# A change to a kernel

A Trainium2 kernel in raw Bass. Each change is traced through the code before it is run; then its result is given, and at the end why.

## The inputs

From the reference program:

~~~python
D_MODEL = 1024
BATCH = 1
SEQ = 1024
DEPTH = 2
HEAD_DIM = 64
N_HEADS = D_MODEL // HEAD_DIM
N_HEADS_A = N_HEADS // 2
N_HEADS_B = N_HEADS - N_HEADS_A
N_HEADS_C = N_HEADS
IDX_HEADS = 16
IDX_DIM = 64
TOPK_MAX = 256
DIL_PATTERNS = ((128, 1), (512, 4), (2048, 16))
Q_BLOCK = 128
D_FF = 2816
CONV_WIDTH = 3
P_DIM = 256
ROPE_THETA = 10000.0
EPS = 1e-6
N_EVEN = (DEPTH + 1) // 2
N_ODD = DEPTH // 2
EVEN_SPLITS = (N_HEADS_A * HEAD_DIM,) * 3 + (N_HEADS_A,) + (N_HEADS_B * HEAD_DIM,) * 3 + (IDX_HEADS * IDX_DIM, IDX_DIM, IDX_HEADS)
WIN_EVEN = int(sum(EVEN_SPLITS))
WIN_ODD = 3 * N_HEADS_C * HEAD_DIM
kernel_name = "fox_dsa_dilated_hybrid_trunk"
_drawn_inputs = setup_inputs
def setup_inputs(seed: int = 0) -> dict:
    key = jax.random.key(seed)
    ks = jax.random.split(key, 24)
    f32 = jnp.float32
    nrm = lambda k, shape, sc: jax.random.normal(k, shape, f32) * sc
    gain = lambda k, shape: 1.0 + 0.05 * jax.random.normal(k, shape, f32)
    return {
        "x": nrm(ks[0], (BATCH, SEQ, D_MODEL), 1.0),
        "p": nrm(ks[1], (DEPTH, BATCH, SEQ, P_DIM), 1.0),
        "norm_mix": gain(ks[2], (DEPTH, D_MODEL)),
        "w_in_even": nrm(ks[3], (N_EVEN, D_MODEL, WIN_EVEN), D_MODEL ** -0.5),
        "b_forget": 3.0 + 0.5 * jax.random.normal(ks[4], (N_EVEN, N_HEADS_A), f32),
        "q_norm_a": gain(ks[5], (N_EVEN, HEAD_DIM)),
        "k_norm_a": gain(ks[6], (N_EVEN, HEAD_DIM)),
        "q_norm_b": gain(ks[7], (N_EVEN, HEAD_DIM)),
        "k_norm_b": gain(ks[8], (N_EVEN, HEAD_DIM)),
        "w_in_odd": nrm(ks[9], (N_ODD, D_MODEL, WIN_ODD), D_MODEL ** -0.5),
        "q_norm_c": gain(ks[10], (N_ODD, HEAD_DIM)),
        "k_norm_c": gain(ks[11], (N_ODD, HEAD_DIM)),
        "w_out": nrm(ks[12], (DEPTH, D_MODEL, D_MODEL), 0.5 * D_MODEL ** -0.5),
        "norm_ffn": gain(ks[13], (DEPTH, D_MODEL)),
        "w_gate": nrm(ks[14], (DEPTH, D_MODEL, D_FF), D_MODEL ** -0.5),
        "w_up": nrm(ks[15], (DEPTH, D_MODEL, D_FF), D_MODEL ** -0.5),
        "conv_w": nrm(ks[16], (DEPTH, CONV_WIDTH, D_FF), CONV_WIDTH ** -0.5),
        "conv_b": nrm(ks[17], (DEPTH, D_FF), 0.02),
        "w_down": nrm(ks[18], (DEPTH, D_FF, D_MODEL), 0.5 * D_FF ** -0.5),
        "norm_ple": gain(ks[19], (DEPTH, D_MODEL)),
        "w_ple_gate": nrm(ks[20], (DEPTH, D_MODEL, D_MODEL), D_MODEL ** -0.5),
        "w_ple_proj": nrm(ks[21], (DEPTH, P_DIM, D_MODEL), 0.5 * P_DIM ** -0.5),
    }
def setup_inputs(seed=0):
    import zlib
    import numpy as np
    out = dict(_drawn_inputs(seed))
    spreads = {}
    factors = {'norm_mix': 4.154,
     'q_norm_a': 8.0,
     'k_norm_a': 8.0,
     'q_norm_b': 8.0,
     'k_norm_b': 8.0,
     'q_norm_c': 8.0,
     'k_norm_c': 8.0,
     'conv_b': 6.852,
     'norm_ple': 8.0}
    for name, (base, spread) in spreads.items():
        noise = np.random.default_rng([zlib.crc32(name.encode()), seed]).standard_normal(out[name].shape)
        drawn = base * np.exp(spread * noise) if base else spread * noise
        out[name] = __import__('jax').numpy.asarray(drawn.astype(out[name].dtype))
    for name, factor in factors.items():
        out[name] = (out[name] * factor).astype(out[name].dtype)
    return out
~~~

## The kernel

This version passes the check below. Parts that the changes do not touch are left out, as marked.

~~~python
from collections import namedtuple
from contextlib import ExitStack
import numpy as np
import concourse.bass as bass
from concourse import mybir
ALU = mybir.AluOpType
ACT = mybir.ActivationFunctionType
AX_X = mybir.AxisListType.X
F32 = mybir.dt.float32
F32R = mybir.dt.float32r
BF16 = mybir.dt.bfloat16
I32 = mybir.dt.int32
P = 128
D = 1024
SEQ = 1024
NT = SEQ // P
KD = D // P
HD = 64
FF = 2816
NFB = FF // P
# ... lines 21 to 27 left out
SCALE = HD ** -0.5
QA, KA, QB, KB_, QI = (512 * n for n in range(5))
# ... lines 30 to 35 stand in the diff
def host_tables():
    half = HD // 2
# ... lines 38 to 48 left out
    square = np.stack([np.eye(P), np.triu(np.ones((P, P))), np.ones((P, P)), fold]).astype(np.float32)
# ... lines 50 to 53 left out
def mm3(pe, out, a_hi, a_lo, b_hi, b_lo, start, stop):
    pe.matmul(out, a_hi, b_lo, start=start, stop=False)
    pe.matmul(out, a_lo, b_hi, start=False, stop=False)
# ... lines 57 to 62 stand in the diff
        self.ctx.__enter__()
# ... lines 64 to 70 stand in the diff
    def sem(self, name):
        self.used.append(self.nc.alloc_semaphore(f"{self.name}_{name}"))
        return self.used[-1]
    def block(self):
        return self.ctx.enter_context(self.nc.Block())
def recycle(nc):
# ... lines 77 to 142 stand in the diff
    kc = KD // CH
    TW = 96
    half = SEQ // 2
    HALF = HD // 2
    ident = square[:, 0, :]
    with Stage(nc, name) as st:
        raw = st.sb("raw", [P, 2, kc, 512])
        w_hi = st.sb("w_hi", [P, 2, KD, 512], F32R)
        w_lo = st.sb("w_lo", [P, 2, KD, 512], F32R)
# ... lines 152 to 154 left out
        feat = st.sb("feat", [P, SEQ])
        out = st.sb("out", [P, 2, 512])
# ... lines 157 to 163 stand in the diff
        stored = [st.sem(f"stored{b}") for b in range(2)]
        tail_hi, tail_lo, feat_done, feat_copied, tok_done, tok_copied = (
            st.sem(n) for n in ("tail_hi", "tail_lo", "feat_done", "feat_copied", "tok_done", "tok_copied"))
        hi_ready, lo_ready, filled, copied, turn_step, key_step = (
            st.sem(n) for n in ("hi_ready", "lo_ready", "filled", "copied", "turn_step", "key_step"))
        block = st.block()
        @block.sync
        def _(sp):
            def load(n):
                s, c = n // CH, n % CH
                if n >= 2:
                    sp.wait_ge(lo_ready, n - 1)
                sp.dma_start(raw[:, n % 2, :, :], strips[s][c * kc * P:(c + 1) * kc * P, :]
                             .rearrange("(k p) n -> p k n", p=P)).then_inc(raw_in[n % 2], 16)
# ... lines 178 to 211 left out
            def square(t):
                act.wait_ge(x_in[t], 16)
                feed.square(act, t)
# ... lines 215 to 247 left out
            def low(n):
                pool.wait_ge(hi_ready, n + 1)
                part = (slice(None), n // CH, slice(n % CH * kc, (n % CH + 1) * kc), slice(0, 512))
                pool.tensor_tensor(w_lo[part], raw[:, n % 2, :, :], w_hi[part].bitcast(F32), ALU.subtract).then_inc(lo_ready, 1)
# ... lines 252 to 265 left out
        def _(dve):
            halves = lambda z: z.rearrange("p (h i d) -> p h i d", i=2, d=HALF)
            def scale(t):
                dve.wait_ge(x_in[t], 16)
                feed.scale(dve, t)
# ... lines 271 to 291 left out
            for u in range(NT * S):
                s, t = u // NT, u % NT
                rotate(u)
                if s == 0 and t + 2 < NT:
                    if t + 3 < NT:
                        scale(t + 3)
                    feed.rest(dve, t + 2)
                if u == 6:
# ... lines 300 to 306 stand in the diff
            dve.tensor_tensor(part[:, :, 1, :], key[:, :, 0, :], angle[:, 1, :, :], ALU.mult).then_inc(key_step, 1)
            dve.wait_ge(key_step, 2)
            dve.tensor_tensor(key, key, angle[:, 0, :, :].unsqueeze(2).to_broadcast([P, NT, 2, HALF]), ALU.mult).then_inc(key_step, 1)
            dve.wait_ge(key_step, 3)
            dve.tensor_tensor(key[:, :, 0, :], key[:, :, 0, :], part[:, :, 0, :], ALU.add).then_inc(key_step, 1)
            dve.tensor_tensor(key[:, :, 1, :], key[:, :, 1, :], part[:, :, 1, :], ALU.subtract).then_inc(key_step, 1)
# ... lines 313 to 346 left out
def projection_stage(nc, name, x, gain, hi, lo, ident, strips, proj, vsplit, stats):
    S = len(strips)
    QK = S - 2
    CH = 4
    kc = KD // CH
    G = 512 // HD
    with Stage(nc, name) as st:
        raw = st.sb("raw", [P, 2, kc, 512])
        w_hi = st.sb("w_hi", [P, 2, KD, 512], F32R)
        w_lo = st.sb("w_lo", [P, 2, KD, 512], F32R)
        out = st.sb("out", [P, 2, 512])
        vout = st.sb("vout", [P, 2, G, 2, HD], F32R)
        sq = st.sb("sq", [P, 512])
# ... lines 360 to 366 stand in the diff
        hi_ready, lo_ready, filled, copied, rounded, rest_done, squared, summed, rstd_step = (
            st.sem(n) for n in ("hi_ready", "lo_ready", "filled", "copied", "rounded", "rest_done", "squared", "summed", "rstd_step"))
# ... lines 369 to 371 left out
        def _(sp):
            def load(n):
                s, c = n // CH, n % CH
                if n >= 2:
                    sp.wait_ge(lo_ready, n - 1)
                sp.dma_start(raw[:, n % 2, :, :], strips[s][c * kc * P:(c + 1) * kc * P, :]
                             .rearrange("(k p) n -> p k n", p=P)).then_inc(raw_in[n % 2], 16)
# ... lines 379 to 438 left out
            def low(n):
                s, c = n // CH, n % CH
                pool.wait_ge(hi_ready, n + 1)
                part = (slice(None), s % 2, slice(c * kc, (c + 1) * kc), slice(0, 512))
                pool.tensor_tensor(w_lo[part], raw[:, n % 2, :, :], w_hi[part].bitcast(F32), ALU.subtract).then_inc(lo_ready, 1)
# ... lines 444 to 491 left out
        def _(pe):
            feed.turn(pe, 0)
            feed.turn(pe, 1)
            for u in range(NT * S):
# ... lines 496 to 503 left out
                for k in range(KD):
                    if t == 0 and k % kc == 0:
                        pe.wait_ge(lo_ready, CH * s + k // kc + 1)
                    mm = mm3(pe, acc[:, u % 4, :], hi[:, k, t * P:(t + 1) * P], lo[:, k, t * P:(t + 1) * P],
                             w_hi[:, s % 2, k, :], w_lo[:, s % 2, k, :], k == 0, k == KD - 1)
# ... lines 509 to 528 stand in the diff
            def load(n):
                s, c = n // CH, n % CH
                if n >= 2:
                    sp.wait_ge(lo_ready, n - 1)
                sp.dma_start(raw[:, n % 2, :, :], w[c * kc * P:(c + 1) * kc * P, s * 512:(s + 1) * 512]
                             .rearrange("(k p) n -> p k n", p=P)).then_inc(raw_in[n % 2], 16)
            for n in range(S * CH):
                load(n)
                if n and x_src is not None:
# ... lines 538 to 549 stand in the diff
                split(n)
            for t in range(2, NT):
# ... lines 552 to 564 stand in the diff
            feed.rest(dve, 1)
            for u in range(NT * S):
                s, t = u // NT, u % NT
                if s == 0 and t + 2 < NT:
                    feed.rest(dve, t + 2)
                if s == 0 and x_src is not None:
                    dve.wait_ge(x_in[t], 16)
# ... lines 572 to 577 stand in the diff
            feed.turn(pe, 1)
            for u in range(NT * S):
                s, t = u // NT, u % NT
                if u >= 4:
                    pe.wait_ge(added, u - 3)
                if s == 0:
                    feed.ready(pe, t)
                for k in range(KD):
# ... lines 586 to 595 stand in the diff
    CH = KA_ // 2
    SLOTS = 6
# ... lines 598 to 600 left out
    with Stage(nc, name) as st:
        hi = st.sb("hi", [P, KD, SLOTS * P], F32R)
        lo = st.sb("lo", [P, KD, SLOTS * P], F32R)
# ... lines 604 to 606 left out
        raw = st.sb("raw", [P, 2, 2, 512])
        w_hi = st.sb("w_hi", [P, 2, KA_, 512], F32R)
        w_lo = st.sb("w_lo", [P, 2, KA_, 512], F32R)
        sg = st.sb("sg", [P, 2, 512])
# ... lines 611 to 618 stand in the diff
            st.sem(n) for n in ("hi_ready", "lo_ready", "filled", "sig_done", "prod_done", "added", "p_turned", "p_rounded", "p_rested"))
        block = st.block()
        U = len(UNITS)
        @block.sync
        def _(sp):
            def load(n):
                s, c = n // CH, n % CH
                if n >= 2:
                    sp.wait_ge(lo_ready, n - 1)
                w, at = (w_gate, 2 * c) if c < KD // 2 else (w_proj, 2 * c - KD)
                sp.dma_start(raw[:, n % 2, :, :], w[at * P:(at + 2) * P, s * 512:(s + 1) * 512]
                             .rearrange("(k p) n -> p k n", p=P)).then_inc(raw_in[n % 2], 16)
# ... lines 631 to 683 left out
            def low(n):
                s, c = n // CH, n % CH
                pool.wait_ge(hi_ready, n + 1)
                part = w_hi[:, s, 2 * c:2 * c + 2, :]
                pool.tensor_tensor(w_lo[:, s, 2 * c:2 * c + 2, :], raw[:, n % 2, :, :], part.bitcast(F32), ALU.subtract).then_inc(lo_ready, 1)
# ... lines 689 to 808 left out
def attention_stage(nc, name, proj, vsplit, q_at, k_at, v_at, nh, rope, q_gain, k_gain, rstd, q_grp, k_grp,
# ... lines 810 to 812 left out
    ROWS, ITEMS = order.rows, order.items
# ... lines 814 to 822 left out
    AHEAD = [(g, i) for it in ITEMS for ahead, g, i in order.logits.get(it, ()) if ahead]
# ... lines 824 to 826 left out
        raw = st.sb("raw", [P, 2, 2, NT, HD])
        xn = st.sb("xn", [P, 2, NT, HD])
# ... lines 829 to 834 left out
            col = st.sb("col", [P, 2, NT])
# ... lines 836 to 859 left out
        raw_in = [st.sem(f"raw_in{b}") for b in range(2)]
        turned, rounded, drained = (st.sem(n) for n in ("turned", "rounded", "drained"))
# ... lines 862 to 887 left out
            def load(h, b):
                for i, at in enumerate((q_at, k_at)):
                    sp.dma_start(raw[:, b, i, :, :],
                                 proj[:, bass.ds(h * HD + at, HD)].rearrange("(t p) c -> p t c", p=P)).then_inc(raw_in[b], 16)
# ... lines 892 to 1110 left out
            def turn(item, b, bank):
                kind, half = item
                for k in range(4):
                    t = half * 4 + k
                    if kind == "c":
                        src = col[:, b, t:t + 1].to_broadcast([P, P])
                    else:
                        src = stage[:, b, "qk".index(kind), t, :, :].rearrange("p c d -> p (c d)")
                    mm = pe.transpose(ring[:, bank, k * P:(k + 1) * P], src, ident)
                mm.then_inc(turned, 1)
# ... lines 1121 to 1217 left out
NSEL = NT - TSEL
class FirstStrip:
    def __init__(self, st, w, mask, consts, b_forget):
        self.w, self.kc, self.consts = w, KD // 4, consts
        self.raw = st.sb("raw", [P, 4, self.kc, 512])
        self.w_hi = st.sb("w_hi", [P, KD, 512], F32R)
        self.w_lo = st.sb("w_lo", [P, KD, 512], F32R)
        self.mask = mask
        self.bias = st.sb("bias", [P, 1, 8])
        self.bits = st.sb("bits", [P, 31], I32)
        self.seen = st.sb("seen", [P, NT - TSEL])
        self.b_forget = b_forget
        self.raw_in = [st.sem(f"raw_in{c}") for c in range(4)]
        self.hi_ready, self.lo_ready, self.const_in = st.sem("hi_ready"), st.sem("lo_ready"), st.sem("const_in")
    def load_consts(self, sp):
        for dst, src in ((self.mask[:], self.consts["mask"]), (self.bits[:], self.consts["bits"]), (self.seen[:], self.consts["seen"]),
                         (self.bias[:, 0, :], self.b_forget.partition_broadcast(P))):
            sp.dma_start(dst, src).then_inc(self.const_in, 16)
    def load(self, sp, c):
        rows = slice(c * self.kc * P, (c + 1) * self.kc * P)
        sp.dma_start(self.raw[:, c, :, :], self.w[rows, :].rearrange("(k p) n -> p k n", p=P)).then_inc(self.raw_in[c], 16)
# ... lines 1239 to 1246 left out
        raw = st.sb("raw", [P, 2, NSEL, HD])
# ... lines 1248 to 1253 left out
        raw_in = [st.sem(f"raw_in{b}") for b in range(2)]
        dup_in, turned, hi_done, lo_done, s_done, relu_done, acc_done, zeroed, s_free = (
            st.sem(n) for n in ("dup_in", "turned", "hi_done", "lo_done", "s_done", "relu_done", "acc_done", "zeroed", "s_free"))
# ... lines 1257 to 1260 left out
        def heads(engine, body, closing=None):
# ... lines 1262 to 1270 left out
            def load(h, b):
                sp.dma_start(raw[:, b, :, :], proj[T0 * P:SEQ, bass.ds(h * HD + QI, HD)].rearrange("(t p) c -> p t c", p=P)).then_inc(raw_in[b], 16)
# ... lines 1273 to 1338 left out
            def turn(h, b, n):
                lo_t, hi_t = halves[n]
                if n == 0:
                    pe.wait_ge(raw_in[b], (h - b) * 8 + 16)
                pe.wait_ge(lo_done, h * 2 + (1 + n))
                pe.sem_inc(seen, 1)
                for k in range(lo_t, hi_t):
                    mm = pe.transpose(ps_t[0:HD, n, (k - lo_t) * P:(k - lo_t + 1) * P], raw[:, b, k, :], ident)
                mm.then_inc(turned, 1)
# ... lines 1348 to 1369 left out
def project_select_stage(nc, name, hi, lo, strips, proj, vsplit, room, stats, score, mask, tail, square, decay, first):
    S = len(strips)
    QK = S - 2
    G = 512 // HD
    NB = 4
    CH = 4
    kc = KD // CH
    NH = 8
    junk, above, eq = (room[:, n * SEQ:(n + 1) * SEQ] for n in range(3))
    hits = room[:, 0:SELW // 2].bitcast(BF16)
    with Stage(nc, name) as st:
        raw = first.raw
        w_hi = [first.w_hi, st.sb("w_hi", [P, KD, 512], F32R)]
        w_lo = [first.w_lo, st.sb("w_lo", [P, KD, 512], F32R)]
# ... lines 1384 to 1386 left out
        half = st.sb("half", [P, NT, G])
        f, a, lf, before = (st.sb(n, [P, NT, NH]) for n in ("f", "a", "lf", "before"))
# ... lines 1389 to 1393 left out
        ps_d = st.ps("d", [P, NT, NH])
        raw_in, hi_ready, lo_ready, const_in = first.raw_in, first.hi_ready, first.lo_ready, first.const_in
        stored = [st.sem(f"stored{b}") for b in range(2)]
        vstored = [st.sem(f"vstored{b}") for b in range(2)]
        filled, copied, taken, rest_done, rstd_step, half_ready = (
            st.sem(n) for n in ("filled", "copied", "taken", "rest_done", "rstd_step", "half_ready"))
# ... lines 1400 to 1412 left out
            def load(s, c):
                sp.wait_ge(lo_ready, CH * (s - 1) + c + 1)
                sp.dma_start(raw[:, c, :, :], strips[s][c * kc * P:(c + 1) * kc * P, :]
                             .rearrange("(k p) n -> p k n", p=P)).then_inc(raw_in[c], 16)
# ... lines 1417 to 1476 left out
            def low(s, b, c):
                pool.wait_ge(hi_ready, s * CH + (c + 1))
                part = (slice(None), slice(c * kc, (c + 1) * kc), slice(0, 512))
                pool.tensor_tensor(w_lo[b][part], raw[:, c, :, :], w_hi[b][part].bitcast(F32), ALU.subtract).then_inc(lo_ready, 1)
# ... lines 1481 to 1563 left out
        def _(pe):
            def body(s, b):
                if isinstance(s, int) and s == QK:
# ... lines 1567 to 1569 left out
                    pe.matmul(flat(ps_d), square[:, 2, :], flat(before), start=False, stop=True).then_inc(sums_done, 1)
                for t in range(NT):
                    pe.wait_ge(taken, NT * s + (t + 1))
                    for k in range(KD):
                        if t == 0 and k % kc == 0:
                            pe.wait_ge(lo_ready, s * CH + (k // kc + 1))
                        mm = mm3(pe, acc[:, t % NB, :], hi[:, k, t * P:(t + 1) * P], lo[:, k, t * P:(t + 1) * P],
                                 w_hi[b][:, k, :], w_lo[b][:, k, :], k == 0, k == KD - 1)
# ... lines 1578 to 1600 stand in the diff
        (gu_done, g_in, base_done, conv1, conv_done, gelu_done, prod_done, hi_done, lo_done, unit_free, down_done,
         added) = (st.sem(n) for n in ("gu_done", "g_in", "base_done", "conv1", "conv_done", "gelu_done", "prod_done",
                                       "hi_done", "lo_done", "unit_free", "down_done", "added"))
        block = st.block()
        @block.sync
        def _(sp):
            def load_gu(blk, b):
                for n, w in enumerate((w_gate, w_up)):
                    sp.dma_start(raw[n][:, b, :].rearrange("p (k n) -> p k n", n=P),
# ... lines 1610 to 1621 stand in the diff
                for b in range(2):
                    sp.wait_ge(w_lo_done, i * 6 + (2 * b + 2))
                    load_gu(2 * i + (b + 2), b)
                sp.wait_ge(w_lo_done, i * 6 + 6)
# ... lines 1626 to 1628 left out
        def _(act):
            def split_gu(grp, b):
                for n in range(2):
                    act.wait_ge(raw_in[n][b], grp * 16 + 16)
                    act.activation(w_hi[n][:, b, :], raw[n][:, b, :], ACT.Copy).then_inc(w_hi_done, 1)
# ... lines 1634 to 1656 left out
            def body(grp, last):
# ... lines 1658 to 1660 left out
                    if not last:
                        next_gu(grp, b)
# ... lines 1663 to 1684 stand in the diff
            next_gu(0, 0)
            for half in range(2):
# ... lines 1687 to 1694 left out
        def _(pool):
            def low(k):
# ... lines 1697 to 1710 stand in the diff
            def low(grp, k):
                n, b = (k % 2, k // 2) if k < 4 else (2, k - 4)
                dve.wait_ge(w_hi_done, grp * 6 + (k + 1))
                if isinstance(grp, int) and (grp, k) == (1, 0):
                    dve.wait_ge(w_lo_done, 6)
                dve.tensor_tensor(w_lo[n][:, b, :], raw[n][:, b, :], w_hi[n][:, b, :].bitcast(F32), ALU.subtract).then_inc(w_lo_done, 1)
# ... lines 1717 to 1740 left out
            def body(grp, last):
# ... lines 1742 to 1749 left out
                if not last:
                    for k in range(2, 6):
# ... lines 1752 to 1775 stand in the diff
            with dve.Fori(0, NG - 2) as i:
                body(i + 1, False)
            body(NG - 1, True)
        @block.tensor
        def _(pe):
            def body(grp):
                feeding = isinstance(grp, int)
                for b in range(2):
                    for half in range(2):
                        u = 4 * grp + (2 * b + half)
                        cols = slice(half * 512, half * 512 + 512)
# ... lines 1787 to 1794 stand in the diff
                                mm = mm3(pe, ps_gu[:, half, n, :], w_hi[n][:, b, k * P:(k + 1) * P], w_lo[n][:, b, k * P:(k + 1) * P],
# ... lines 1796 to 1804 stand in the diff
                        pe.wait_ge(lo_done, grp * 4 + 3)
                    if t == NT // 2:
                        pe.wait_ge(lo_done, grp * 4 + 4)
                    for n in range(2):
                        m = 2 * t + n
                        pe.wait_ge(added, grp * 16 + (m + 1))
                        for b in range(2):
                            mm = mm3(pe, ps_d[:, m % 4, :], a_hi[:, b, t * P:(t + 1) * P], a_lo[:, b, t * P:(t + 1) * P],
                                     w_hi[2][:, b, n * 512:(n + 1) * 512], w_lo[2][:, b, n * 512:(n + 1) * 512], b == 0, b == 1)
                        mm.then_inc(down_done, 1)
# ... lines 1815 to 1825 stand in the diff
def load_stage(nc, name, pairs):
    with Stage(nc, name) as st:
        moved = st.sem("moved")
        block = st.block()
        @block.sync
        def _(sp):
            for dst, src in pairs:
                sp.dma_start(dst, src).then_inc(moved, 16)
            sp.wait_ge(moved, 16 * len(pairs))
def trunk(nc, a, out):
# ... lines 1836 to 1838 left out
    Stage.used.clear()
    with Stage(nc, "k") as top:
        x = top.sb("x", [P, NT, D])
# ... lines 1842 to 1857 stand in the diff
                        lo = hs.sb("lo", [P, KD, SEQ], F32R)
                        w = a["w_in_even"][0]
                        index_projection_stage(nc, L + "qi", x, a["x"][0], square, a["c_square"].rearrange("s p c -> p s c"),
# ... lines 1861 to 1863 left out
                        with Stage(nc, L + "w") as ws:
                            first = FirstStrip(ws, w[:, HEADS_SRC[0]:HEADS_SRC[0] + 512], mask,
# ... lines 1866 to 1872 left out
                        hi = hs.sb("hi", [P, KD, SEQ], F32R)
                        lo = hs.sb("lo", [P, KD, SEQ], F32R)
# ... lines 1875 to 1878 left out
                with Stage(nc, L + "m") as ms:
                    merged = ms.sb("merged", [P, NT, D])
# ... lines 1881 to 1887 left out
                    else:
                        with Stage(nc, L + "att") as at:
                            sliding = at.sb("mask", [P, SEQ])
                            masks = [sliding[:, SEQ - (t + 1) * P:SEQ] for t in range(NT)]
                            attention_stage(nc, L + "dil", proj, vsplit, 0, 1024, 0, 16, a["c_rope"], a["q_norm_c"][0], a["k_norm_c"][0],
# ... lines 1893 to 1906 stand in the diff
            recycle(nc)
# ... lines 1908 to 1922 left out
~~~

## The check

Each version is built for the chip and then run in the instruction-level simulator with its race detector on. The run must end, and the outputs must be finite and agree with the reference within bounds. A version can fail by a data race, a semaphore race, a deadlock, NaN or inf, wrong values, a read of memory that it has not written, or a refusal by the build. The simulator fills memory that was never written with NaN and refuses most reads of bytes that still belong to an earlier tile. The race detector takes semaphore waits and drains, with what follows from them, as order. Queue order serves between TensorE's matmuls and transposes, except in the row-tile case below; on another engine it does not order a compute instruction's write after an earlier compute instruction's read, whatever the distance. It also counts as data races, when nothing orders them, two engines on one PSUM bank and 32-partition quadrant, reads included; two matmuls from different row tiles of one tiling mode into one bank and quadrant; and two Pool instructions in which different Q7 cores both read or both write the same 16 partitions, the cores being counted from each operand's start partition. A wait on an engine's compute instruction covers its earlier compute instructions. Most reads of SBUF or PSUM bytes last written under another tensor's name are refused, padding included.

## Change 1, to the kernel above

~~~diff
--- before.py
+++ after.py
@@ -30,6 +30,9 @@
 PROJW = 3072
 F_AT, KI_AT, WI_AT = 0, 8, 72
 TAILW = 88
+KB = 1024
+MERGED_AT, HI_AT, LO_AT, STRIP_AT = (32 * n * KB for n in range(4))
+EXTRA_AT, SMALL_AT = 160 * KB, 172 * KB
 INDEX_SRC = [3080, 3592]
 HEADS_SRC = [0, 512, 1544, 2056, 1024, 2568]
 ODD_VALUES = (4, 5)
@@ -57,6 +60,7 @@
     return pe.matmul(out, a_hi, b_hi, start=False, stop=stop)
 class Stage:
     used = []
+    zone = 0
     def __init__(self, nc, name):
         self.nc, self.name, self.ctx = nc, name, ExitStack()
     def __enter__(self):
@@ -64,7 +68,9 @@
         return self
     def __exit__(self, *a):
         return self.ctx.__exit__(*a)
-    def sb(self, name, shape, dt=F32):
+    def sb(self, name, shape, dt=F32, at=None):
+        if at is not None:
+            return self.nc.alloc_sbuf_tensor_at(f"{self.name}_{name}", shape, dt, offset=self.zone + at)
         return self.ctx.enter_context(self.nc.sbuf_tensor(f"{self.name}_{name}", shape, dt))
     def ps(self, name, shape, dt=F32):
         return self.ctx.enter_context(self.nc.psum_tensor(f"{self.name}_{name}", shape, dt))
@@ -77,66 +83,70 @@
     nc.clear_and_free_semaphores(list(Stage.used))
     Stage.used.clear()
     nc.all_engine_barrier()
+class Norm:
+    def __init__(self, st, xn, junk, gain):
+        self.xn, self.junk, self.g = xn, junk, gain
+        self.ss, self.half, self.rstd = (st.sb(n, [P, NT]) for n in ("ss", "mhalf", "rstd"))
 class Feed:
-    def __init__(self, st, src, hi, lo, banks, ident, gain=None, xn=None, junk=None, slots=NT):
-        self.src, self.hi, self.lo, self.banks, self.ident, self.gain, self.slots = src, hi, lo, banks, ident, gain, slots
-        if gain is not None:
-            self.xn = st.sb("xn", [P, 2, D]) if xn is None else xn
-            self.junk = st.sb("junk", [P, D])[:] if junk is None else junk
-            self.g = st.sb("gain", [P, D])
-            self.ss, self.half, self.rstd = (st.sb(n, [P, NT]) for n in ("ss", "mhalf", "rstd"))
+    def __init__(self, st, src, hi, lo, banks, ident, gain=None, norm=None, slot=lambda t: t, first=0, tag="f_"):
+        self.src, self.hi, self.lo, self.banks, self.ident, self.gain, self.slot = src, hi, lo, banks, ident, gain, slot
+        self.norm, self.first = norm, first
         self.gain_in, self.squared, self.mean, self.rooted, self.scaled = (
-            st.sem(n) for n in ("gain_in", "f_squared", "f_mean", "f_rooted", "f_scaled"))
-        self.turned, self.rounded, self.rested = (st.sem(n) for n in ("f_turned", "f_rounded", "f_rested"))
+            st.sem(tag + n) for n in ("gain_in", "squared", "mean", "rooted", "scaled"))
+        self.turned, self.rounded, self.rested = (st.sem(tag + n) for n in ("turned", "rounded", "rested"))
     def load(self, sp):
-        sp.dma_start(self.g[:], self.gain.partition_broadcast(P)).then_inc(self.gain_in, 16)
+        sp.dma_start(self.norm.g[:], self.gain.partition_broadcast(P)).then_inc(self.gain_in, 16)
     def square(self, act, t):
-        if t:
-            act.wait_ge(self.squared, t)
-        act.activation(self.junk, self.src[:, t, :], ACT.Square, accum_out=self.ss[:, t:t + 1]).then_inc(self.squared, 1)
+        n = t - self.first
+        if n:
+            act.wait_ge(self.squared, n)
+        act.activation(self.norm.junk, self.src[:, t, :], ACT.Square, accum_out=self.norm.ss[:, t:t + 1]).then_inc(self.squared, 1)
     def prepare(self, pool):
-        pool.memset(self.half[:], -0.5).then_inc(self.mean, 1)
+        pool.memset(self.norm.half[:], -0.5).then_inc(self.mean, 1)
         pool.wait_ge(self.mean, 1)
     def root(self, pool, t):
-        part = self.ss[:, t:t + 1]
-        pool.wait_ge(self.squared, t + 1)
+        n = t - self.first
+        part = self.norm.ss[:, t:t + 1]
+        pool.wait_ge(self.squared, n + 1)
         pool.tensor_scalar(part, part, 1.0 / D, EPS, ALU.mult, ALU.add).then_inc(self.mean, 1)
-        pool.wait_ge(self.mean, t + 2)
-        pool.tensor_tensor(self.rstd[:, t:t + 1], part, self.half[:, t:t + 1], ALU.pow).then_inc(self.rooted, 1)
+        pool.wait_ge(self.mean, n + 2)
+        pool.tensor_tensor(self.norm.rstd[:, t:t + 1], part, self.norm.half[:, t:t + 1], ALU.pow).then_inc(self.rooted, 1)
     def scale(self, dve, t):
+        n = t - self.first
         if t == 0:
             dve.wait_ge(self.gain_in, 16)
-        if t >= 2:
-            dve.wait_ge(self.turned, 2 * (t - 1))
-        dve.wait_ge(self.rooted, t + 1)
-        dve.scalar_tensor_tensor(self.xn[:, t % 2, :], self.src[:, t, :], self.rstd[:, t:t + 1], self.g[:],
+        if n >= 2:
+            dve.wait_ge(self.turned, 2 * (n - 1))
+        dve.wait_ge(self.rooted, n + 1)
+        dve.scalar_tensor_tensor(self.norm.xn[:, t % 2, :], self.src[:, t, :], self.norm.rstd[:, t:t + 1], self.norm.g[:],
                                  ALU.mult, ALU.mult).then_inc(self.scaled, 1)
     def turn(self, pe, t):
+        n = t - self.first
         if self.gain is not None:
-            pe.wait_ge(self.scaled, t + 1)
+            pe.wait_ge(self.scaled, n + 1)
         for h in range(2):
-            if t >= 2:
-                pe.wait_ge(self.rested, 2 * (t - 2) + h + 1)
+            if n >= 2:
+                pe.wait_ge(self.rested, 2 * (n - 2) + h + 1)
             for k in range(4):
                 col = (4 * h + k) * P
-                src = self.src[:, t, col:col + P] if self.gain is None else self.xn[:, t % 2, col:col + P]
+                src = self.src[:, t, col:col + P] if self.gain is None else self.norm.xn[:, t % 2, col:col + P]
                 mm = pe.transpose(self.banks[t % 2][h][:, k * P:(k + 1) * P], src, self.ident)
             mm.then_inc(self.turned, 1)
     def part(self, t, h):
-        at = t % self.slots * P
+        at = self.slot(t) * P
         return slice(None), slice(4 * h, 4 * h + 4), slice(at, at + P)
     def round(self, act, t):
         for h in range(2):
-            act.wait_ge(self.turned, 2 * t + h + 1)
+            act.wait_ge(self.turned, 2 * (t - self.first) + h + 1)
             act.activation(self.hi[self.part(t, h)], self.banks[t % 2][h].rearrange("p (k n) -> p k n", n=P),
                            ACT.Copy).then_inc(self.rounded, 1)
     def rest(self, dve, t):
         for h in range(2):
-            dve.wait_ge(self.rounded, 2 * t + h + 1)
+            dve.wait_ge(self.rounded, 2 * (t - self.first) + h + 1)
             dve.tensor_tensor(self.lo[self.part(t, h)], self.banks[t % 2][h].rearrange("p (k n) -> p k n", n=P),
                               self.hi[self.part(t, h)].bitcast(F32), ALU.subtract).then_inc(self.rested, 1)
     def ready(self, pe, t):
-        pe.wait_ge(self.rested, 2 * (t + 1))
+        pe.wait_ge(self.rested, 2 * (t - self.first + 1))
 def index_projection_stage(nc, name, x, x_src, square, square_src, gain, hi, lo, strips, tails, proj, at, tail, rope):
     S = len(strips)
     CH = 4
@@ -157,7 +167,8 @@
         angle = st.sb("angle", [P, 2, NT, HALF])
         acc = st.ps("acc", [P, 4, 512])
         tp = st.ps("tp", [P, 4, 512])
-        feed = Feed(st, x, hi, lo, [[tp[:, 2 * i + h, :] for h in range(2)] for i in range(2)], ident, gain, junk=feat[:])
+        norm = Norm(st, st.sb("xn", [P, 2, D]), feat[:], st.sb("gain", [P, D]))
+        feed = Feed(st, x, hi, lo, [[tp[:, 2 * i + h, :] for h in range(2)] for i in range(2)], ident, gain, norm)
         square_in, tail_in, angle_in = st.sem("square_in"), st.sem("tail_in"), st.sem("angle_in")
         x_in = [st.sem(f"x_in{t}") for t in range(NT)]
         raw_in = [st.sem(f"raw_in{b}") for b in range(2)]
@@ -300,7 +311,7 @@
                     dve.wait_ge(tail_hi, 1)
                     dve.tensor_tensor(wt_lo[:, :, 0:TAILW], raw_t[:, :, 0:TAILW], wt_hi[:, :, 0:TAILW].bitcast(F32), ALU.subtract).then_inc(tail_lo, 1)
             key = tail[:, :, KI_AT:KI_AT + HD].rearrange("p t (i d) -> p t i d", i=2)
-            part = feed.xn[:, 0, 0:NT * HD].rearrange("p (t i d) -> p t i d", i=2, d=HALF)
+            part = norm.xn[:, 0, 0:NT * HD].rearrange("p (t i d) -> p t i d", i=2, d=HALF)
             dve.wait_ge(feed.turned, 2 * NT)
             dve.wait_ge(tok_copied, 2)
             dve.tensor_tensor(part[:, :, 0, :], key[:, :, 1, :], angle[:, 1, :, :], ALU.mult).then_inc(key_step, 1)
@@ -360,7 +371,8 @@
         half = st.sb("half", [P, NT, G])
         acc = st.ps("acc", [P, 4, 512])
         tp = st.ps("tp", [P, 4, 512])
-        feed = Feed(st, x, hi, lo, [[tp[:, 2 * i + h, :] for h in range(2)] for i in range(2)], ident, gain)
+        norm = Norm(st, st.sb("xn", [P, 2, D]), st.sb("junk", [P, D])[:], st.sb("gain", [P, D]))
+        feed = Feed(st, x, hi, lo, [[tp[:, 2 * i + h, :] for h in range(2)] for i in range(2)], ident, gain, norm)
         raw_in = [st.sem(f"raw_in{b}") for b in range(2)]
         stored = [st.sem(f"stored{b}") for b in range(2)]
         vstored = [st.sem(f"vstored{b}") for b in range(2)]
@@ -509,20 +521,35 @@
                 mm.then_inc(filled, 1)
                 if s == 0 and t + 2 < NT:
                     feed.turn(pe, t + 2)
-def output_stage(nc, name, merged, hi, lo, ident, w, x, x_src=None):
+class FfnBuffers:
+    def __init__(self, st, gain, w_gate, w_up):
+        self.gain, self.sources = gain, (w_gate, w_up)
+        self.raw = [st.sb(f"raw_{n}", [P, 2, 1024], at=MERGED_AT + 8 * i * KB) for i, n in enumerate("gud")]
+        places = [STRIP_AT + n * KB for n in (0, 8, 32)]
+        self.w_hi = [st.sb(f"w_hi_{n}", [P, 2, 1024], F32R, at=at) for n, at in zip("gud", places)]
+        places = [STRIP_AT + n * KB for n in (16, 24, 40)]
+        self.w_lo = [st.sb(f"w_lo_{n}", [P, 2, 1024], F32R, at=at) for n, at in zip("gud", places)]
+        self.act_f = st.sb("act_f", [P, 2, 512], at=MERGED_AT + 28 * KB)
+        self.norm = Norm(st, self.raw[2], self.act_f[:].rearrange("p a b -> p (a b)"), st.sb("gain", [P, D], at=MERGED_AT + 24 * KB))
+def output_stage(nc, name, merged, hi, lo, ident, w, x, nxt, x_src=None):
     S = 2
     CH = 4
     kc = KD // CH
+    AHEAD = NT - 1
     with Stage(nc, name) as st:
-        raw = st.sb("raw", [P, 2, kc, 512])
-        w_hi = st.sb("w_hi", [P, S, KD, 512], F32R)
-        w_lo = st.sb("w_lo", [P, S, KD, 512], F32R)
+        raw = st.sb("raw", [P, 2, kc, 512], at=EXTRA_AT)
+        w_hi = [st.sb(f"w_hi{s}", [P, KD, 512], F32R, at=STRIP_AT + 32 * s * KB) for s in range(S)]
+        w_lo = [st.sb(f"w_lo{s}", [P, KD, 512], F32R, at=STRIP_AT + (32 * s + 16) * KB) for s in range(S)]
         acc = st.ps("acc", [P, 4, 512])
         tp = st.ps("tp", [P, 4, 512])
-        feed = Feed(st, merged, hi, lo, [[tp[:, 2 * i + h, :] for h in range(2)] for i in range(2)], ident)
+        banks = [[tp[:, 2 * i + h, :] for h in range(2)] for i in range(2)]
+        feed = Feed(st, merged, hi, lo, banks, ident)
+        nfeed = Feed(st, x, hi, lo, banks, ident, nxt.gain, nxt.norm, tag="n_")
         raw_in = [st.sem(f"raw_in{b}") for b in range(2)]
         x_in = [st.sem(f"x_in{t}") for t in range(NT)]
-        hi_ready, lo_ready, filled, added = (st.sem(n) for n in ("hi_ready", "lo_ready", "filled", "added"))
+        n_raw_in = [st.sem(f"n_raw_in{b}") for b in range(2)]
+        hi_ready, lo_ready, filled, added, n_hi_ready, n_lo_ready = (
+            st.sem(n) for n in ("hi_ready", "lo_ready", "filled", "added", "n_hi_ready", "n_lo_ready"))
         block = st.block()
         @block.sync
         def _(sp):
@@ -538,12 +565,22 @@
                     sp.dma_start(x[:, n - 1, :], x_src[(n - 1) * P:n * P, :]).then_inc(x_in[n - 1], 16)
             if x_src is not None:
                 sp.dma_start(x[:, NT - 1, :], x_src[(NT - 1) * P:NT * P, :]).then_inc(x_in[NT - 1], 16)
+            sp.wait_ge(feed.turned, 2 * NT)
+            nfeed.load(sp)
+            for b in range(2):
+                for dst, src in zip(nxt.raw, nxt.sources):
+                    sp.dma_start(dst[:, b, :].rearrange("p (k n) -> p k n", n=P),
+                                 src[:, b * P:(b + 1) * P].rearrange("(k p) n -> p k n", p=P)).then_inc(n_raw_in[b], 16)
         @block.scalar
         def _(act):
             def split(n):
                 s, c = n // CH, n % CH
                 act.wait_ge(raw_in[n % 2], 16 * (n // 2 + 1))
-                act.activation(w_hi[:, s, c * kc:(c + 1) * kc, :], raw[:, n % 2, :, :], ACT.Copy).then_inc(hi_ready, 1)
+                act.activation(w_hi[s][:, c * kc:(c + 1) * kc, :], raw[:, n % 2, :, :], ACT.Copy).then_inc(hi_ready, 1)
+            def split_next(b):
+                act.wait_ge(n_raw_in[b], 32)
+                for n in range(2):
+                    act.activation(nxt.w_hi[n][:, b, :], nxt.raw[n][:, b, :], ACT.Copy).then_inc(n_hi_ready, 1)
             feed.round(act, 0)
             feed.round(act, 1)
             for n in range(CH):
@@ -552,13 +589,30 @@
                 feed.round(act, t)
                 if t >= 4:
                     split(CH + t - 4)
+            act.wait_ge(filled, NT)
+            split_next(0)
+            split_next(1)
+            for t in range(AHEAD):
+                act.wait_ge(added, NT + t + 1)
+                nfeed.square(act, t)
+                if t:
+                    nfeed.round(act, t - 1)
+            nfeed.round(act, AHEAD - 1)
         @block.gpsimd
         def _(pool):
             for n in range(S * CH):
                 s, c = n // CH, n % CH
                 pool.wait_ge(hi_ready, n + 1)
-                part = (slice(None), s, slice(c * kc, (c + 1) * kc), slice(0, 512))
-                pool.tensor_tensor(w_lo[part], raw[:, n % 2, :, :], w_hi[part].bitcast(F32), ALU.subtract).then_inc(lo_ready, 1)
+                part = (slice(None), slice(c * kc, (c + 1) * kc), slice(0, 512))
+                pool.tensor_tensor(w_lo[s][part], raw[:, n % 2, :, :], w_hi[s][part].bitcast(F32), ALU.subtract).then_inc(lo_ready, 1)
+            nfeed.prepare(pool)
+            for k in range(4):
+                n, b = k % 2, k // 2
+                pool.wait_ge(n_hi_ready, k + 1)
+                pool.tensor_tensor(nxt.w_lo[n][:, b, :], nxt.raw[n][:, b, :], nxt.w_hi[n][:, b, :].bitcast(F32),
+                                   ALU.subtract).then_inc(n_lo_ready, 1)
+            for t in range(AHEAD):
+                nfeed.root(pool, t)
         @block.vector
         def _(dve):
             feed.rest(dve, 0)
@@ -572,6 +626,10 @@
                 cols = x[:, t, s * 512:(s + 1) * 512]
                 dve.wait_ge(filled, u + 1)
                 dve.tensor_tensor(cols, acc[:, u % 4, :], cols, ALU.add).then_inc(added, 1)
+                if s == 1 and t:
+                    nfeed.rest(dve, t - 1)
+                if s == 1 and t < AHEAD:
+                    nfeed.scale(dve, t)
         @block.tensor
         def _(pe):
             feed.turn(pe, 0)
@@ -586,10 +644,12 @@
                     if t == 0 and k % kc == 0:
                         pe.wait_ge(lo_ready, CH * s + k // kc + 1)
                     mm = mm3(pe, acc[:, u % 4, :], hi[:, k, t * P:(t + 1) * P], lo[:, k, t * P:(t + 1) * P],
-                             w_hi[:, s, k, :], w_lo[:, s, k, :], k == 0, k == KD - 1)
+                             w_hi[s][:, k, :], w_lo[s][:, k, :], k == 0, k == KD - 1)
                 mm.then_inc(filled, 1)
                 if s == 0 and t + 2 < NT:
                     feed.turn(pe, t + 2)
+                if s == 1 and t:
+                    nfeed.turn(pe, t - 1)
 def ple_stage(nc, name, x, gain, ident, p_in, w_gate, w_proj):
     KP = PD // P
     KA_ = KD + KP
@@ -611,8 +671,9 @@
         ps_g = st.ps("ps_g", [P, 2, 512])
         ps_p = st.ps("ps_p", [P, 2, 512])
         tp = st.ps("tp", [P, 4, 512])
-        feed = Feed(st, x, hi, lo, [[tp[:, 2 * i + h, :] for h in range(2)] for i in range(2)], ident, gain,
-                    junk=sg[:].rearrange("p a b -> p (a b)"), slots=SLOTS)
+        norm = Norm(st, st.sb("xn", [P, 2, D]), sg[:].rearrange("p a b -> p (a b)"), st.sb("gain", [P, D]))
+        feed = Feed(st, x, hi, lo, [[tp[:, 2 * i + h, :] for h in range(2)] for i in range(2)], ident, gain, norm,
+                    slot=lambda t: t % SLOTS)
         raw_in = [st.sem(f"raw_in{b}") for b in range(2)]
         p_in_sem = [st.sem(f"p_in{i}") for i in range(2)]
         hi_ready, lo_ready, filled, sig_done, prod_done, added, p_turned, p_rounded, p_rested = (
@@ -1578,23 +1639,20 @@
                     mm.then_inc(filled, 1)
             pe.sem_inc(taken, NB)
             strip_loop(pe, body)
-def ffn_stage(nc, name, x, gain, hi, lo, w_gate, w_up, w_down, conv_w, conv_b, ident):
+def ffn_stage(nc, name, x, buf, hi, lo, w_gate, w_up, w_down, conv_w, conv_b, ident):
     NG = NFB // 2
+    LAST = NT - 1
+    raw, w_hi, w_lo, act_f = buf.raw, buf.w_hi, buf.w_lo, buf.act_f
     with Stage(nc, name) as st:
-        cw4 = st.sb("cw4", [4 * NFB, P])
-        cw = st.sb("cw", [P, 4, 32])
-        raw = [st.sb(f"raw_{n}", [P, 2, 1024]) for n in "gud"]
-        w_hi = [st.sb(f"w_hi_{n}", [P, 2, 1024], F32R) for n in "gud"]
-        w_lo = [st.sb(f"w_lo_{n}", [P, 2, 1024], F32R) for n in "gud"]
-        g = st.sb("g", [P, SEQ + P])
-        c = st.sb("c", [P, 2, 512])
-        act_f = st.sb("act_f", [P, 2, 512])
-        a_hi = st.sb("a_hi", [P, 2, SEQ], F32R)
-        a_lo = st.sb("a_lo", [P, 2, SEQ], F32R)
+        g = st.sb("g", [P, SEQ + P], at=EXTRA_AT)
+        c = st.sb("c", [P, 2, 512], at=EXTRA_AT + 4608)
+        cw = st.sb("cw", [P, 4, 32], at=EXTRA_AT + 8704)
+        cw4 = st.sb("cw4", [4 * NFB, P], at=EXTRA_AT + 9216)
+        a_hi = st.sb("a_hi", [P, 2, SEQ], F32R, at=STRIP_AT + 48 * KB)
+        a_lo = st.sb("a_lo", [P, 2, SEQ], F32R, at=STRIP_AT + 56 * KB)
         ps_gu = st.ps("gu", [P, 2, 2, 512])
         ps_d = st.ps("d", [P, 4, 512])
-        feed = Feed(st, x, hi, lo, [[ps_d[:, 2 * i + h, :] for h in range(2)] for i in range(2)], ident, gain,
-                    xn=raw[2], junk=g[:, P:P + D])
+        feed = Feed(st, x, hi, lo, [[ps_d[:, 2 * i + h, :] for h in range(2)] for i in range(2)], ident, buf.gain, buf.norm, first=LAST)
         cw_in, cw_t, ready = st.sem("cw_in"), st.sem("cw_t"), st.sem("ready")
         raw_in = [[st.sem(f"raw_in_{n}{b}") for b in range(2)] for n in "gud"]
         w_hi_done, w_lo_done = st.sem("w_hi_done"), st.sem("w_lo_done")
@@ -1610,12 +1668,12 @@
                                  w[:, bass.ds(blk * P, P)].rearrange("(k p) n -> p k n", p=P)).then_inc(raw_in[n][b], 16)
             def load_down(blk, b):
                 sp.dma_start(raw[2][:, b, :], w_down[bass.ds(blk * P, P), :]).then_inc(raw_in[2][b], 16)
-            feed.load(sp)
-            load_gu(0, 0)
+            for n in range(2):
+                for b in range(2):
+                    sp.sem_inc(raw_in[n][b], 16)
             sp.dma_start(cw4[0:3 * NFB, :], conv_w.rearrange("c (b p) -> (c b) p", p=P)).then_inc(cw_in, 16)
             sp.dma_start(cw4[3 * NFB:4 * NFB, :], conv_b.rearrange("(b p) -> b p", p=P)).then_inc(cw_in, 16)
-            load_gu(1, 1)
-            sp.wait_ge(feed.turned, 2 * NT)
+            sp.wait_ge(feed.turned, 2)
             for b in range(2):
                 load_down(b, b)
             with sp.Fori(0, NG - 1) as i:
@@ -1663,22 +1721,11 @@
                 if not last:
                     act.wait_ge(down_done, grp * 16 + 17)
                     split_down(grp + 1)
-            for t in range(3):
-                feed.square(act, t)
-            feed.round(act, 0)
-            split_gu(0, 0)
-            feed.square(act, 3)
-            for t in range(1, 4):
-                feed.round(act, t)
-            for t in range(4, NT):
-                feed.square(act, t)
-            split_gu(0, 1)
-            feed.round(act, 4)
-            feed.round(act, 5)
-            feed.round(act, 6)
-            feed.round(act, 7)
+            act.sem_inc(w_hi_done, 4)
+            feed.square(act, LAST)
+            feed.round(act, LAST)
             act.wait_ge(ready, 2)
-            act.wait_ge(feed.squared, NT)
+            act.wait_ge(feed.squared, 1)
             unit(0, 0, 0)
             unit(0, 0, 1)
             split_down(0)
@@ -1697,14 +1744,10 @@
                 n, b = (k % 2, k // 2) if k < 4 else (2, k - 4)
                 pool.wait_ge(w_hi_done, k + 1)
                 pool.tensor_tensor(w_lo[n][:, b, :], raw[n][:, b, :], w_hi[n][:, b, :].bitcast(F32), ALU.subtract).then_inc(w_lo_done, 1)
+            pool.sem_inc(w_lo_done, 4)
             feed.prepare(pool)
-            for t in range(3):
-                feed.root(pool, t)
-            low(0)
-            low(1)
-            for t in range(3, NT):
-                feed.root(pool, t)
-            for k in range(2, 6):
+            feed.root(pool, LAST)
+            for k in range(4, 6):
                 low(k)
         @block.vector
         def _(dve):
@@ -1752,24 +1795,10 @@
                         low(grp + 1, k)
             dve.sem_inc(conv_done, 1)
             dve.memset(g[:, 0:2], 0.0).then_inc(ready, 1)
-            feed.scale(dve, 0)
-            feed.scale(dve, 1)
-            feed.rest(dve, 0)
-            feed.scale(dve, 2)
-            feed.rest(dve, 1)
-            feed.scale(dve, 3)
-            feed.rest(dve, 2)
-            feed.scale(dve, 4)
-            feed.rest(dve, 3)
+            feed.scale(dve, LAST)
             dve.wait_ge(cw_t, 1)
             dve.tensor_copy(cw[:, :, 0:NFB], ps_gu[:, 1, 1, 0:4 * NFB].rearrange("p (a b) -> p a b", b=NFB)).then_inc(ready, 1)
-            feed.scale(dve, 5)
-            feed.rest(dve, 4)
-            feed.scale(dve, 6)
-            feed.rest(dve, 5)
-            feed.scale(dve, 7)
-            feed.rest(dve, 6)
-            feed.rest(dve, 7)
+            feed.rest(dve, LAST)
             dve.wait_ge(ready, 2)
             dve.wait_ge(w_lo_done, 4)
             body(0, False)
@@ -1787,8 +1816,8 @@
                         if half == 0:
                             pe.wait_ge(w_lo_done, grp * 6 + (2 * b + 2))
                         pe.wait_ge(unit_free, u + 1)
-                        if feeding and b == 0:
-                            feed.ready(pe, 4 * half + 3)
+                        if feeding and b == 0 and half == 1:
+                            feed.ready(pe, LAST)
                             pe.wait_ge(ready, 2)
                         for n in range(2):
                             for k in range(KD):
@@ -1796,9 +1825,10 @@
                                          hi[:, k, cols], lo[:, k, cols], k == 0, k == KD - 1)
                             if n == 1:
                                 mm.then_inc(gu_done, 1)
-                            if feeding and b == 0 and half == 0:
-                                feed.turn(pe, 4 + 2 * n)
-                                feed.turn(pe, 5 + 2 * n)
+                            if feeding and b == 0 and half == 0 and n == 0:
+                                pe.wait_ge(cw_in, 32)
+                                pe.transpose(ps_gu[:, 1, 1, 0:4 * NFB], cw4[:], ident[0:4 * NFB, 0:4 * NFB]).then_inc(cw_t, 1)
+                                feed.turn(pe, LAST)
                 pe.wait_ge(w_lo_done, grp * 6 + 6)
                 for t in range(NT):
                     if t == 0:
@@ -1815,11 +1845,6 @@
             pe.sem_inc(unit_free, 2)
             pe.sem_inc(added, 4)
             pe.sem_inc(down_done, 1)
-            for t in range(3):
-                feed.turn(pe, t)
-            pe.wait_ge(cw_in, 32)
-            pe.transpose(ps_gu[:, 1, 1, 0:4 * NFB], cw4[:], ident[0:4 * NFB, 0:4 * NFB]).then_inc(cw_t, 1)
-            feed.turn(pe, 3)
             body(0)
             with pe.Fori(0, NG - 1) as i:
                 body(i + 1)
@@ -1842,16 +1867,17 @@
         square = top.sb("square", [P, 4, P])
         ident = square[:, 0, :]
         fold = square[:, 3, 0:HD]
+        stats = top.sb("stats", [P, NT, 32])
+        Stage.zone = nc.sbuf_base
         for layer in range(2):
             L = f"l{layer}"
             even = layer == 0
             with Stage(nc, L + "mix") as mix:
-                stats = mix.sb("stats", [P, NT, 32])
                 if even:
                     flat = x[:].rearrange("p t d -> p (t d)")
                     score, room = flat[:, 0:SELW], flat[:, SELW:]
-                    mask = mix.sb("mask", [P, 2 * P])
-                    decay = mix.sb("decay", [P, NT, 8])
+                    mask = mix.sb("mask", [P, 2 * P], at=SMALL_AT - 512)
+                    decay = mix.sb("decay", [P, NT, 8], at=SMALL_AT + 512)
                     with Stage(nc, L + "h") as hs:
                         tail = hs.sb("tail", [P, NT, TAILW])
                         hi = hs.sb("hi", [P, KD, SEQ], F32R)
@@ -1893,14 +1919,13 @@
                                             stats, 0, 16, masks, None, merged, 0, ident, fold, None,
                                             mask_load=(sliding[:], a["c_mask"][1]))
                     recycle(nc)
-                    hi = ms.sb("hi", [P, KD, SEQ], F32R)
-                    lo = ms.sb("lo", [P, KD, SEQ], F32R)
-                    output_stage(nc, L + "out", merged, hi, lo, ident, a["w_out"][layer], x, a["x"][0] if even else None)
-            recycle(nc)
-            with Stage(nc, L + "ffn") as hs:
-                hi = hs.sb("hi", [P, KD, SEQ], F32R)
-                lo = hs.sb("lo", [P, KD, SEQ], F32R)
-                ffn_stage(nc, L + "ff", x, a["norm_ffn"][layer], hi, lo, a["w_gate"][layer], a["w_up"][layer], a["w_down"][layer],
+            hi = top.sb(L + "hi", [P, KD, SEQ], F32R, at=HI_AT)
+            lo = top.sb(L + "lo", [P, KD, SEQ], F32R, at=LO_AT)
+            with Stage(nc, L + "ff") as fs:
+                buf = FfnBuffers(fs, a["norm_ffn"][layer], a["w_gate"][layer], a["w_up"][layer])
+                output_stage(nc, L + "out", merged, hi, lo, ident, a["w_out"][layer], x, buf, a["x"][0] if even else None)
+                recycle(nc)
+                ffn_stage(nc, L + "ff", x, buf, hi, lo, a["w_gate"][layer], a["w_up"][layer], a["w_down"][layer],
                           a["conv_w"][layer], a["conv_b"][layer], ident)
             recycle(nc)
             ple_stage(nc, L + "pg", x, a["norm_ple"][layer], ident, a["p"][layer, 0], a["w_ple_gate"][layer], a["w_ple_proj"][layer])
~~~

### Trace

1. The diff, hunk by hunk.
 - Constants: `MERGED_AT, HI_AT, LO_AT, STRIP_AT` at 0, 32, 64 and 96 KiB; `EXTRA_AT` 160 KiB, `SMALL_AT` 172 KiB.
 - `Stage`: `zone`, and `sb(..., at=None)`, which places a tensor at `self.zone + at` outside the context stack.
 - `Norm`: takes xn, junk and gain; allocates `ss`, `mhalf`, `rstd` with `st.sb`.
 - `Feed`: buffers come from `norm`, counts are offset by `first`, columns by `slot`, semaphore names by `tag`.
 - Index, projection and ple stages: build a `Norm` of stack tensors.
 - `FfnBuffers`: raw g/u/d, weight halves, `act_f` and gain at fixed places, then one `Norm`.
 - `output_stage`: fixed `raw`, `w_hi`, `w_lo`; a second feed `nfeed` for tiles 0..6; prefetch and split of two gate/up blocks; five or so new semaphores.
 - `ffn_stage`: fixed buffers, feed for tile 7 only, credits by `sem_inc`, `cw4` transpose moved.
 - `trunk`: `stats` to the top, `Stage.zone = nc.sbuf_base`, mask and decay fixed, `hi`/`lo` fixed, one stage around output and FFN.

2. Fixed map, relative to `zone`. Raw g is 2*1024*4 = 8192 B at 0, raw u at 8 KiB, raw d at 16 KiB, gain at 24 KiB, `act_f` at 28 KiB to 32 KiB. These fill exactly the 32 KiB of `merged` ([8, 1024] fp32). `hi` takes 32 to 64 KiB, `lo` 64 to 96. Output weights: strip 0 hi/lo at 96 and 112, strip 1 at 128 and 144, end 160. FFN: g and u at 96 to 128, d at 128 to 144, `a_hi` 144, `a_lo` 152. At `EXTRA_AT`: g 4608 B, c to 8704, cw to 9216, cw4 to 9728. Among the tensors with an `at`, no two that must live together overlap.

3. Does it fit? x 32768 + square 2048 + stats 1024 = 35840 B before the zone. `decay` ends at 176128 + 512 + 256 = 176896. The sum is 212736 B against about 208 KiB = 212992. That fits narrowly if the base is zero. Mask spans 171.5 to 172.5 KiB and decay starts where it ends.

4. Where does `merged` lie? `merged = ms.sb("merged", [P, NT, D])` has no `at`, so it comes from the stack. In `mix`, nothing is now on the stack: `stats` moved up, mask and decay are fixed. With `Stage.zone = nc.sbuf_base` taken as the stack level after `stats`, `merged` starts at zone + 0, which is what `MERGED_AT = 0` says. The fixed allocator cannot be raising that level: mask and decay sit at 172 KiB, and the stage then still takes `tail`, `hi`, `lo` and more than 64 KiB of strips from the stack.

5. Which other tensors take the stack after `merged` is released? `mix` and `ms` have closed by the time `hi = top.sb(L + "hi", ..., at=HI_AT)` is reached, so the level is zone + 0 again. Then `buf = FfnBuffers(fs, ...)` ends in `Norm(st, self.raw[2], ...)`, and its constructor runs `self.ss, self.half, self.rstd = (st.sb(n, [P, NT]) for n in ("ss", "mhalf", "rstd"))`, with no `at`. Each is 8*4 = 32 B. They fall at about zone + 0, + 32 and + 64, that is inside `merged` tile 0 and inside raw g, block 0 (`at=MERGED_AT + 8 * i * KB`, i = 0). No argument moves them elsewhere, and no printed line raises the stack first.

6. Are the accesses to these shared bytes ordered? Writers: SP does `sp.wait_ge(feed.turned, 2 * NT)`, `nfeed.load(sp)`, then the DMA into `nxt.raw[0][:, 0, :]`, bytes 0 to 4095. Pool runs its eight `low` steps, then `nfeed.prepare(pool)`: `pool.memset(self.norm.half[:], -0.5)`, bytes 32 to 63. Pool waited only for `hi_ready` 8, which ScalarE gives after `feed.round(7)`, hence after `turned` 16. Both writers follow the last transpose of `merged`, so `merged` itself is safe. Between the two writers nothing stands: SP does not wait on `nfeed.mean` or on anything from Pool after `lo_ready` 7 (its load of n = 7 waits 6), and Pool waits for `n_hi_ready` only after the memset. DMA write and memset touch the same bytes with no order.

7. Is there a second such pair? ScalarE after `split_next(1)` does `nfeed.square(act, 0)`, whose `accum_out=self.norm.ss[:, 0:1]` writes bytes 0 to 3. Pool's k = 0 subtraction reads `nxt.raw[0][:, 0, :]`, the same bytes. ScalarE waits `n_raw_in`, `filled` and `added`, never `n_lo_ready`; Pool's read is not ordered before the accumulate. Content fails anyway: raw g columns 8 to 15 would hold -0.5, or `mhalf` would hold weights, and the read of bytes last written under another name would be refused.

8. The remaining places: recycling of weights. `split_next` writes 96 to 112 KiB, strip 0 of the output, after `act.wait_ge(filled, NT)`: unit 7 ends strip 0. Pool's `w_lo` writes follow `n_hi_ready`. Closed.

9. `nfeed` against `hi` columns and the tp banks. For s = 1, t = 1, PE issues the matmuls of tile 1, then `nfeed.turn(0)`, which waits `scaled` 1, given by VectorE after unit (1, 0). `round(0)` overwrites columns of tile 0 only after `turned` 2, later than the tile 0 matmuls; the Trainium skill's TensorE page says matmuls complete in program order. Tile 0 needs no `rested` wait: `scaled` 1 follows all of VectorE's earlier `feed.rest`. Middle t = 4: `turn(3)` waits `rested` 2*(3-2)+h+1 = 3, 4, tile 1, already done. Last t = 7: `turn(6)`, `round(6)`, `rest(6)`; no cycle.

10. FFN credits. `raw_in` gets 16 each on gate/up, `w_hi_done` 4, `w_lo_done` 4, then `low(4)` waits `w_hi_done` 5 and 6 as before. Tile 7 uses n = 0: `squared` 1, `mean` 2, `rooted` 1, `scaled` 1, `turned` 2, `rested` 2, agreeing with `sp.wait_ge(feed.turned, 2)` and `feed.ready(pe, LAST)`. `cw4` goes into the half 1, n 1 bank before unit half 1, which waits `ready` 2. Closed. These counts do not touch the fault of step 6.

11. Weighing. The overlap of the `Norm` statistics with raw g rests on two printed facts: no `at` for them, and a stack at zone + 0. The memset against the prefetch DMA is unordered on any schedule and comes before any reader. The refused read is the near rival, since a later reader of `mhalf` or raw g meets the other name's bytes; wrong values would come last. The forecast is a data race in the first layer's output stage.

Verdict before the run: it fails with a data race (chance of passing: 8 in 100).

### Result

The version failed with a data race.

~~~text
RaceCondition: Single-core race (core 0)
WRITE(l0ff_mhalf) without proper synchronization with prior op WRITE(l0ff_raw_g_8605) that updates l0out_n_raw_in0 to 16, but this WRITE only waited on l0out_n_raw_in0 >= 0 since its last clear or decrement (26 increments before that are not counted). The prior op is SDMA packets on HWDGE queue of SP (qSPDynamicHW) engines 0,1,2,3,4,5,6,7,8,9,10,11,12,13,14,15 (#203 on engine 0).
Prior Instruction I-8648 :  SP DMACopy out=[dt.float32@l0ff_raw_g_8605_set:[[2048, 128], [128, 8], [1, 128]]] in=[dt.float32@in_w_gate_set:[[2816, 128], [360448, 8], [1, 128]]] queue=qSPDynamicHW mode=Copy oob_is_err=True cce_op=AluOpType.bypass single_packet=False ant_dge_precooked=True  update:S[l0out_n_raw_in0]+=16
Current Instruction I-8775 :  PL Memset out=[dt.float32@l0ff_mhalf_set:[[8, 128], [1, 8]]] mode=Const constant=3204448256  update:S[l0out_n_mean]++1
~~~

## Trying a fix

Steps 5 and 6 found it: I-8648 is the prefetch into `l0ff_raw_g_8605`, I-8775 the `l0ff_mhalf` memset, which waited for `l0out_n_raw_in0` only at 0. The three `Norm` statistics need fixed places of their own, which also ends step 7's pair.

~~~diff
--- before.py
+++ after.py
@@ -532,4 +532,6 @@
         self.act_f = st.sb("act_f", [P, 2, 512], at=MERGED_AT + 28 * KB)
         self.norm = Norm(st, self.raw[2], self.act_f[:].rearrange("p a b -> p (a b)"), st.sb("gain", [P, D], at=MERGED_AT + 24 * KB))
+        self.norm.ss, self.norm.half, self.norm.rstd = (
+            st.sb(n, [P, NT], at=EXTRA_AT + 10 * KB + 32 * i) for i, n in enumerate(("n_ss", "n_mhalf", "n_rstd")))
 def output_stage(nc, name, merged, hi, lo, ident, w, x, nxt, x_src=None):
     S = 2
~~~

The statistics in use now take 96 bytes from `EXTRA_AT` + 10240. The output `raw` ends at +8192, `cw4` at +9728, and the mask starts at +11776, so nothing live shares them. The stack tensors that `Norm` still makes are replaced before any instruction uses them, so their bytes at zone + 0 are not touched under those names. No count changes. The remaining risk is a second fault in the FFN credits or the reused places, hidden so far by the race. Chance of passing: 87 in 100.

The patched version passed the check.

The pass confirms, in the simulator and not on a chip, that the reported race is gone. The patch cures the fault by giving the statistics their own bytes; it adds no wait and keeps the prefetch overlap. It takes 96 B more at fixed places, while the three tensors that `Norm` still makes on the stack lie unused. The three moves ran together, so the share of `ss` and `rstd` is not proven alone.

## Why change 1 failed

The rule is the check's data-race rule: two writes to the same bytes, other than between TensorE's matmuls and transposes, where queue order serves except in the row-tile case, need a semaphore wait or a drain between them, or what follows from these, and Pool's memset waits for nothing that the prefetch raises.

A chip would be harmed (not run). Both tensors own the same bytes, so either gate weights become -0.5 or the exponent becomes weights. The Trainium skill's DMA page makes the completion semaphore the order.

In the earlier kernel, raw g and the statistics all came from the stack, so they had separate bytes.

The trace in hindsight. The forecast was right. Step 5 decided it by placing the three unplaced columns in raw g; step 6 found the very pair the message names.

Step 1 is false in "five or so new semaphores": `nfeed` creates 8, with two `n_raw_in` and `n_hi_ready`, `n_lo_ready`, so 12. Step 10 gives both counts to `low(4)`; it waits for 5, and `low(5)` waits for 6. Step 9 is false in letting `round(0)` write only after `turned` 2: its first half waits for `turned` 1 alone, which still follows the tile 0 matmuls. Step 11 says that the memset comes before any reader, but nothing orders it before `split_next(0)`, which reads raw g after waits on `filled` and `n_raw_in` alone.

Steps 4 and 5 rested on a guess that `nc.sbuf_base` is the stack level, which step 11 counts among its printed facts; the message bears it out for `mhalf`.

The second fault, in step 7 (`ss` against Pool's read of raw g), is likely real but was not reported. The patched version lacks it, since `ss` moves too. The fit doubt of step 3 was already settled for the builder when the failing version got as far as its run.

To carry over. When a change mixes tensors at fixed offsets with stack-allocated ones, list every allocation without an offset, helper constructors included, and find the stack level at that moment. Then check those bytes against each fixed tensor that is live.
